# A change to a kernel

A Trainium2 kernel in raw Bass. Each change is traced through the code before it is run; then its result is given, and at the end why.

## The inputs

From the reference program:

~~~python
D_MODEL = 1024
BATCH = 1
SEQ = 256
DEPTH = 2
DEC_BATCH = 8
DEC_SEQ = 1
PAST_LEN = 2048
PAGE_SIZE = 128
MIX_WIDTH = D_MODEL
HG_WIDTH = 3 * D_MODEL // 8
HG_DK = 64
HG_DV = 64
HG_HEADS = HG_WIDTH // HG_DV
RET_WIDTH = 3 * D_MODEL // 8
RET_DV = 64
RET_HEADS = RET_WIDTH // RET_DV
RET_DK = RET_DV // 2
RET_QK = RET_HEADS * RET_DK
S5_WIDTH = MIX_WIDTH - HG_WIDTH - RET_WIDTH
S5_GROUP = 16
S5_GROUPS = S5_WIDTH // S5_GROUP
S5_STATE = 64
D_FF = 4 * D_MODEL
IN_WIDTH = 4 * HG_WIDTH + 2 * RET_QK + 2 * RET_WIDTH + S5_WIDTH
CHUNK = 16
ROPE_BASE = 10000.0
EPS = 1e-5
ALPHA = (2.0 * DEPTH) ** 0.25
BETA = (8.0 * DEPTH) ** -0.25
kernel_name = "hymba_hgrn2_retnet_s5_deepnorm_step"
~~~

The reference program's inputs, by name, type and shape:

~~~text
x_prompt: float32 [1, 256, 1024]
x_sample: float32 [8, 1, 1024]
state_hgrn: float32 [2, 8, 6, 64, 64]
state_ret: float32 [2, 8, 6, 32, 64]
state_s5_re: float32 [2, 8, 16, 64]
state_s5_im: float32 [2, 8, 16, 64]
w_in: float32 [2, 1024, 2944]
hgrn_lb_logits: float32 [2, 384]
hgrn_norm_w: float32 [2, 64]
ret_norm_w: float32 [2, 384]
s5_log_dt: float32 [2, 16]
s5_a_re: float32 [2, 16, 64]
s5_a_im: float32 [2, 16, 64]
s5_b_re: float32 [2, 16, 64, 16]
s5_b_im: float32 [2, 16, 64, 16]
s5_c_re: float32 [2, 16, 16, 64]
s5_c_im: float32 [2, 16, 16, 64]
s5_d: float32 [2, 256]
s5_glu_w: float32 [2, 256, 256]
s5_glu_b: float32 [2, 256]
w_out: float32 [2, 1024, 1024]
ln1_w: float32 [2, 1024]
ln1_b: float32 [2, 1024]
w_up: float32 [2, 1024, 4096]
w_down: float32 [2, 4096, 1024]
ln2_w: float32 [2, 1024]
ln2_b: float32 [2, 1024]
~~~

## The kernel

This version passes the check below. Parts that the changes do not touch are left out, as marked.

~~~python
from contextlib import ExitStack
import numpy as np
import concourse.bass as bass
from concourse import mybir
ALU = mybir.AluOpType
ACT = mybir.ActivationFunctionType
F32 = mybir.dt.float32
F32R = mybir.dt.float32r
U8 = mybir.dt.uint8
DEPTH = 2
D_MODEL = 1024
SEQ = 256
NSAMP = 8
PAST_LEN = 2048
T = SEQ + NSAMP
KT = D_MODEL // 128
# ... lines 17 to 21 left out
FF_TILES = 32
# ... lines 23 to 30 left out
SU, HF, HQ, HI, RQ, RK, RV, HGT, RG = 0, 2, 5, 8, 11, 13, 15, 18, 21
# ... lines 32 to 35 left out
UP_B = DOWN_A + 2 * KT
DOWN_B = UP_B + FF_TILES // 2
N_CHUNKS = DOWN_B + 2 * KT
# ... lines 39 to 53 left out
PV = {}
_at = 0
for _name, _n in (("log_dt", 8), ("a_re", 8), ("a_im", 8), ("d", 2), ("glu_b", 2), ("hg_norm", 1), ("ret_norm", 3),
                  ("ln1_w", 8), ("ln1_b", 8), ("ln2_w", 8), ("ln2_b", 8), ("logits", 3)):
# ... lines 58 to 62 left out
for _name, _n in (("ident", 128), ("head_mean", 128), ("model_mean", 128), ("cos", T), ("sin", T),
                  ("decay", HEADS * 256), ("k_decay", 512), ("gamma", 2), ("eps", 1), ("pair_sum", 2), ("quad_sum", 4), ("steps", S5_CHUNKS)):
# ... lines 65 to 69 left out
def _plan(step, *names, layers=range(DEPTH)):
    for layer in layers:
        PLAN[layer][step] += names
# ... lines 73 to 89 left out
for _l in range(DEPTH):
# ... lines 91 to 101 left out
    _plan((18, 10)[_l], ("glu", 0), ("glu", 1), layers=(_l,))
    _plan(15 + _s, ("hg_far", 0), ("hg_far", 1), layers=(_l,))
    _plan(16, ("tr_rk", 0), ("tr_rk", 1), ("ret_score", 0), ("ret_score", 1), layers=(_l,))
    _plan(16 + _s, ("tr_hkd", 0), ("tr_hkd", 1), layers=(_l,))
    _plan(17, ("ret_score", 2), ("ret_score", 3), layers=(_l,))
    _plan(18, ("tr_rv_sample",), ("tr_rk_sample",), ("tr_rv", 0), ("tr_rv", 1), ("ret_score", 4), ("ret_score", 5), layers=(_l,))
    _plan(17 + _s, ("hg_o_sample",), ("hg_o", 0), ("hg_o", 1), ("hg_o", 2), ("hg_state",), layers=(_l,))
    _plan(19 + _s, ("hg_ms",), layers=(_l,))
    if _l:
        _plan(21, ("hg_rs", 0), ("hg_rs", 1), ("hg_rs", 2), layers=(_l,))
_plan(20, ("ret_kv", 0), ("ret_kv", 1), ("ret_o", 0), ("ret_o", 1), ("ret_o", 2), ("ret_state",))
_plan(21, ("ret_o_sample",))
# ... lines 114 to 121 stand in the diff
_plan(OUT0 + 7, ("ln1_mu", 3), ("ln1_sq", 3))
BEHIND_SEVEN = 4
_plan(UP_A, *[(_n, _k) for _k in range(4, KT) for _n in ("ln1_mu", "ln1_sq")])
# ... lines 125 to 133 stand in the diff
BY_ROW_TILE = ("hg_level", "hg_far", "ret_score")
UNITS_DONE = {}
for _at in UNIT_ORDER:
# ... lines 137 to 142 stand in the diff
          y_out, hg_p_out, rt_p_out, s5_p_out, hg_s_out, rt_s_out, s5_s_out):
    with ExitStack() as ctx:
        def sb(name, shape, dt=F32):
            return ctx.enter_context(nc.sbuf_tensor(name, shape, dt))
        def sem(name):
            return ctx.enter_context(nc.semaphore(name))
# ... lines 149 to 151 left out
        a_high = sb("a_high", [128, KT, T], F32R)
        a_low = sb("a_low", [128, KT, T], F32R)
        X1 = sb("X1", [128, KT, T])
# ... lines 155 to 175 left out
        with ExitStack() as residual_stream:
            X = residual_stream.enter_context(nc.sbuf_tensor("X", [128, KT, T], F32))
            with ExitStack() as mixers:
                def msb(name, shape, dt=F32):
                    return mixers.enter_context(nc.sbuf_tensor(name, shape, dt))
# ... lines 181 to 189 left out
        with ExitStack() as mlp:
            def fsb(name, shape, dt=F32):
                return mlp.enter_context(nc.sbuf_tensor(name, shape, dt))
# ... lines 193 to 228 left out
        sq0 = flat(KT * T, KT * T + T)
        sq_r = flat(KT * T + T, KT * T + 2 * T)
        ln1_shift, ln1_d, ln1_rs = (late[:, 4874 + T * i:4874 + T * i + T] for i in range(3))
        pre_high = [pre_a[:, k, :] for k in range(KT)]
        pre_low = [pre_a[:, KT, :], pre_a[:, KT + 1, :]] + [pre_x[:, WIDE * i:WIDE * i + WIDE] for i in range(KT - 2)]
        sq = flat(0, KT * T).rearrange("p (a b) -> p a b", a=KT)
        def cv(name):
            a, n = CV[name]
            return consts[:, a:a + n]
        def pv(l, name):
            a, n = PV[name]
            return vecs[:, l, a:a + n]
# ... lines 241 to 265 left out
        unit_done = sem("unit_done")
# ... lines 267 to 289 left out
        rsd_ready = sem("rsd_ready")
        hrs_ready = sem("hrs_ready")
        rrs_ready = sem("rrs_ready")
# ... lines 293 to 299 stand in the diff
        xsq_ready = sem("xsq_ready")
        columns_ready = sem("columns_ready")
        prehigh_ready = sem("prehigh_ready")
# ... lines 303 to 306 left out
        sums_ready = sem("sums_ready")
        linear_ready = sem("linear_ready")
        linear_relu = sem("linear_relu")
# ... lines 310 to 316 stand in the diff
        stp_ready = sem("stp_ready")
        dve_step = sem("dve_step")
        par_ready = sem("par_ready")
# ... lines 320 to 340 left out
        gelarg_ready = sem("gelarg_ready")
        gelu_done = sem("gelu_done")
        glu_done = sem("glu_done")
# ... lines 344 to 353 stand in the diff
        s5fin_ready = sem("s5fin_ready")
        cleared = sem("cleared")
        outs = {n: sem("stored_" + n) for n in ("y", "hg_p", "rt_p", "s5_p", "hg_s", "rt_s", "s5_s")}
# ... lines 357 to 359 left out
        def wait_unit(eng, l, name):
# ... lines 361 to 363 left out
            elif name[0] == "hg_far":
# ... lines 365 to 367 left out
            else:
                eng.wait_ge(unit_done, UNITS_DONE[l, name])
        def bank(l, name):
            return mix_bank[unit_index(l, name) % MIX_BANKS]
# ... lines 372 to 378 left out
        def dense_tile(eng, l, c):
            eng.wait_ge(chunk_done, l * N_CHUNKS + c + 1)
# ... lines 381 to 384 left out
        def _(sp):
            sp.dma_start(vecs[:, :, :], vectors).then_inc(vecs_loaded, 16)
            for n in range(DEPTH * N_CHUNKS):
                if n == 2:
                    sp.wait_ge(x_loaded[3], 16)
# ... lines 390 to 398 stand in the diff
                pool.dma_start(S_hg[:, :, :, :], state_hg[l]).then_inc(states_loaded, 16)
                pool.dma_start(S_rt[:, :, :, :], state_rt[l]).then_inc(states_loaded, 16)
            def own_block(l, i):
# ... lines 402 to 406 left out
                elif i == 5:
                    wait_unit(pool, l, ("tr_hkd", 1))
                elif l:
                    wait_unit(pool, l - 1, ("ret_kv", 1))
                src = vs_tok[:, i // 3, 128 * (i % 3):128 * (i % 3) + 128]
# ... lines 412 to 427 left out
            for l in range(DEPTH):
# ... lines 429 to 431 left out
                else:
                    pool.wait_ge(chunk_done, l * N_CHUNKS)
                    pool.memset(level_space, 0.0).then_inc(cleared, 1)
                for k in range(N_IN):
                    if k > 2:
                        pool.wait_ge(chunk_done, l * N_CHUNKS + k - 2)
# ... lines 438 to 444 left out
                    if k == (21, 18)[l]:
                        pool.wait_ge(shg_ready, 3 * l + 3)
                        pool.dma_start(hg_s_out[l], S_hg[:, :, :, :]).then_inc(outs["hg_s"], 16)
                        pool.wait_ge(s5fin_ready, 2 * l + 2)
                        pool.dma_start(s5_p_out[l], s5fin[:, :, :]).then_inc(outs["s5_p"], 16)
                        pool.dma_start(s5_s_out[l], s5xs[:, :, :, :]).then_inc(outs["s5_s"], 16)
                pool.wait_ge(srt_ready, 2 * l + 2)
                pool.dma_start(rt_s_out[l], S_rt[:, :, :, :]).then_inc(outs["rt_s"], 16)
# ... lines 453 to 458 stand in the diff
                    pool.dma_start(mats[:, :], matrices[l + 1]).then_inc(mats_loaded, 16)
                    pool.wait_ge(outs["hg_s"], 16 * (l + 1))
                    pool.wait_ge(outs["rt_s"], 16 * (l + 1))
# ... lines 462 to 467 stand in the diff
        def _(pe):
            def unit(l, name):
                g = unit_index(l, name)
                need(pe, unit_free[g % MIX_BANKS], g // MIX_BANKS)
                return mix_bank[g % MIX_BANKS]
            def s5_tab_in(l, u):
# ... lines 474 to 476 left out
                b = unit(l, u)
# ... lines 478 to 480 left out
                mm.then_inc(unit_done, 1)
            def s5_tab_near(l, u):
# ... lines 483 to 492 left out
                mm.then_inc(unit_done, 1)
            def s5_sel(l, u):
# ... lines 495 to 500 left out
                mm.then_inc(unit_done, 1)
            def s5_in(l, u):
# ... lines 503 to 511 left out
                mm.then_inc(unit_done, 1)
            def s5_in_sample(l, u):
# ... lines 514 to 520 left out
                mm.then_inc(unit_done, 1)
            def s5_out(l, u):
# ... lines 523 to 537 left out
            def s5_out_sample(l, u):
# ... lines 539 to 545 left out
                mm.then_inc(unit_done, 1)
            def transposes(l, u, src, rows, cols):
# ... lines 548 to 550 left out
                mm.then_inc(unit_done, 1)
# ... lines 552 to 596 left out
            def hg_level(l, u):
# ... lines 598 to 604 left out
                for f in range(3):
                    for t in range(2):
                        for i in range(4 if r < PACKED_LEVELS else 2 if r == 5 else 1):
                            to = BLOCK * i if r < PACKED_LEVELS else 64 * i
# ... lines 609 to 636 left out
            def hg_kv(l, u):
# ... lines 638 to 644 left out
                mm.then_inc(unit_done, 1)
            def ret_kv(l, u):
# ... lines 647 to 649 left out
                for h in range(4 * i, min(4 * i + 4, HEADS)):
# ... lines 651 to 654 left out
                    if h in (3, 5):
                        mm.then_inc(unit_done, 1)
            def hg_o(l, u):
# ... lines 658 to 670 left out
                mm.then_inc(unit_done, 1)
            def hg_o_sample(l, u):
# ... lines 673 to 678 left out
                mm.then_inc(unit_done, 1)
            def ret_o_sample(l, u):
# ... lines 681 to 686 left out
                mm.then_inc(unit_done, 1)
# ... lines 688 to 699 left out
            def ret_state(l, u):
# ... lines 701 to 709 left out
                mm.then_inc(unit_done, 1)
            def ret_o(l, u):
# ... lines 712 to 722 left out
                mm.then_inc(unit_done, 1)
            def glu(l, u):
# ... lines 725 to 728 left out
                mm.then_inc(unit_done, 1)
            def head_mean(l, u, src):
                b = unit(l, u)
                pe.matmul(b[:, 0:T], cv("head_mean"), src, start=True, stop=True).then_inc(unit_done, 1)
            def head_power(l, u, w):
# ... lines 734 to 737 left out
                mm.then_inc(unit_done, 1)
            def head_spread(l, u, w):
# ... lines 740 to 745 left out
                mm.then_inc(unit_done, 1)
# ... lines 747 to 749 left out
            def hg_rs(l, u):
# ... lines 751 to 755 left out
            def ret_var(l, u):
                pe.wait_ge(rsq_ready, 3 * l + 3)
                head_power(l, u, 1)
# ... lines 759 to 776 stand in the diff
                pe.wait_ge(ready, n)
                mm = pe.matmul(b[:, 0:T], cv("model_mean"), src[:, k, :], start=(k == first), stop=(k == last))
                if k == last:
                    mm.then_inc(unit_done, 1)
            def ln1_shift_(l, u):
                partial_mean(l, u, xraw_ready, 4 * l + u[1] + 1, X1, 0, 1)
            def ln1_mu(l, u):
# ... lines 784 to 798 stand in the diff
                bnk = stream_bank[g % STREAM_BANKS]
                first = c < DOWN_A or (UP_B <= c < DOWN_B) or (c - DOWN_A) % 2 == 0
                last = c < DOWN_A or (UP_B <= c < DOWN_B) or (c - DOWN_A) % 2 == 1
# ... lines 802 to 805 left out
                down = DOWN_A <= c < UP_B or c >= DOWN_B
                width = WIDE if UP_A <= c < DOWN_A else T
                for kk in kks:
                    if down:
                        k = kk + (0 if first else 8)
                        xh, xl = h_high[:, k, :], h_low[:, k, :]
                        if c in (DOWN_A, DOWN_A + 1, DOWN_B, DOWN_B + 1):
                            pe.wait_ge(h_ready, 32 * l + (FF_HALF if c >= DOWN_B else 0) + k + 1)
# ... lines 814 to 818 left out
                    else:
                        k = MIX_ORDER[kk] if OUT0 <= c < UP_A else kk
                        xh, xl = a_high[:, k, :], a_low[:, k, :]
                        if c in (0, OUT0, UP_B):
                            pe.wait_ge(a_ready, 24 * l + 8 * (0, OUT0, UP_B).index(c) + kk + 1)
# ... lines 824 to 855 left out
        def _(act):
            def tile(l, c):
                return dense_tile(act, l, c)
            def got(l, name):
                wait_unit(act, l, name)
                return bank(l, name), unit_freed(l, name)
            def copied(s, n, freed):
                act.wait_ge(s, n)
                act.sem_inc(freed, 1)
            def split_high(n):
# ... lines 866 to 870 left out
                act.activation(w_high[:, n % SPLIT_SLOTS, :], w_raw[:, n % RAW_SLOTS, :], ACT.Copy).then_inc(high_ready, 1)
            def s5_dt(l):
                act.activation(par[:, 0, :], pv(l, "log_dt"), ACT.Exp).then_inc(act_params, 1)
# ... lines 874 to 879 left out
            def table_copies(l, lx, part):
                if part == 0:
                    for t in range(4):
                        b, fu = got(l, ("s5_tab_in", lx, t))
                        act.activation(tab_in[:, 2 * t:2 * t + 2, :, :], b[:, :].rearrange("p (j r n) -> p j r n", j=2, r=2), ACT.Copy).then_inc(tab_ready, 1)
                        copied(tab_ready, 12 * lx + t + 1, fu)
                else:
                    for h in range(2):
                        b, fu = got(l, ("s5_tab_near", lx, h))
                        bv = b[:, :].rearrange("p (j n) -> p j n", j=4)
                        for i in range(S5_STEP):
                            rows = slice(32 * i, 32 * i + 32)
                            act.activation(s5_near[rows, 4 * h:4 * h + 4, 32 * i:128], bv[rows, :, 32 * i:128], ACT.Copy).then_inc(tab_ready, 1)
                        copied(tab_ready, 12 * lx + 4 * h + 8, fu)
            def near_top(l, r):
                n = 32 if r == 5 else 64
                for h in range(2):
                    b, fu = got(l, ("hg_level", r, h))
                    bv = b[:, 0:6 * n].rearrange("p (f t c) -> p f t c", f=HG_FT, t=2)
                    for at in (0, 64) if r == 5 else (0,):
                        act.activation(near[at:at + n, h, :, :, at + n:at + 2 * n], bv[at:at + n, :, :, :], ACT.Copy).then_inc(near_top_ready, 1)
                    copied(near_top_ready, 10 * l + (2 * h + 2 if r == 5 else 9 + h), fu)
            def near_unpack(l):
                act.wait_ge(near_ready, 10 * l + 10)
                for i in range(4):
                    rows = slice(BLOCK * i, BLOCK * i + BLOCK)
                    act.activation(near[rows, :, :, :, BLOCK * i:BLOCK * i + BLOCK],
                                   near_packed[rows, :, :, :].rearrange("p h (f t) c -> p h f t c", t=2), ACT.Copy).then_inc(near_top_ready, 1)
            def gate_sigmoid(l, i):
                p, _ = tile(l, HGT + i)
                act.activation(gates[:, i, :], p, ACT.Sigmoid).then_inc(gsig_ready, 1)
            def mixer_work(l, c):
                if HF < c <= HF + 3:
# ... lines 913 to 916 left out
                    act.activation(sig_n[:, i, :], p, ACT.Sigmoid, scale=-1.0).then_inc(sig_ready, 1)
# ... lines 918 to 987 left out
                if c == (19, 11)[l]:
                    for m in range(2):
                        b, fu = got(l, ("glu", m))
                        act.activation(gel[:, m, :], b[:, 0:T], ACT.Sigmoid, bias=pv(l, "glu_b")[:, m:m + 1]).then_inc(gel_ready, 1)
                        copied(gel_ready, 3 * l + m + 2, fu)
                if c == 16 + s:
                    for h in range(2):
                        b, fu = got(l, ("hg_far", h))
                        act.activation(far[:, h, :, :], b[:, 0:384].rearrange("p (a b) -> p a b", a=3), ACT.Copy).then_inc(far_ready, 1)
                        copied(far_ready, 2 * l + h + 1, fu)
                if c == 17 + s:
                    for t in range(2):
                        b, fu = got(l, ("tr_hkd", t))
                        act.activation(kt_hg[:, t, :], b[:, 0:384], ACT.Copy).then_inc(kt_ready, 1)
                        copied(kt_ready, 2 * l + t + 1, fu)
                if c == 18 + s:
                    b, fu = got(l, ("hg_o_sample",))
                    pv_ = b[:, 0:24].rearrange("p (f b h) -> p f b h", f=3, b=4)
                    for h in range(2):
                        for bb in range(2):
                            dst = MIX[64 * h:64 * h + 64, 0:3, SEQ:T].rearrange("p f (b c) -> p f b c", c=2)[:, :, :, bb]
                            act.activation(dst, pv_[64 * bb:64 * bb + 64, :, :, h], ACT.Copy).then_inc(ohg_copied, 1)
                    copied(ohg_copied, 7 * l + 4, fu)
                    for ft in range(3):
                        b, fu = got(l, ("hg_o", ft))
                        act.activation(MIX[:, ft, 0:SEQ], b[:, 0:SEQ], ACT.Copy).then_inc(ohg_copied, 1)
                        copied(ohg_copied, 7 * l + 4 + ft + 1, fu)
                        act.activation(head_sq[:, ft, :], MIX[:, ft, :], ACT.Square).then_inc(hsq_ready, 1)
                    b, fu = got(l, ("hg_state",))
                    if l:
                        act.wait_ge(outs["hg_p"], 16 * l)
                        act.wait_ge(outs["rt_p"], 16 * l)
                    act.activation(st_p[:, 0:3, :], b[:, 0:192].rearrange("p (a b) -> p a b", a=3), ACT.Copy).then_inc(stp_ready, 1)
                    copied(stp_ready, 3 * l + 1, fu)
                if c == 19:
                    b, fu = got(l, ("tr_rv_sample",))
                    act.activation(vs_tok[:, 1, :], b[0:NSAMP, 0:384], ACT.Copy).then_inc(vs_ready, 1)
                    copied(vs_ready, 2 * l + 2, fu)
                    b, fu = got(l, ("tr_rk_sample",))
                    act.activation(kr_tok, b[0:NSAMP, 0:256], ACT.Copy).then_inc(ks_ready, 1)
                    copied(ks_ready, 2 * l + 2, fu)
                    for t in range(2):
                        b, fu = got(l, ("tr_rv", t))
                        act.activation(V_tok[:, t, 1, :], b[:, 0:384], ACT.Copy).then_inc(vtok_ready, 1)
# ... lines 1032 to 1034 left out
                if c == 21:
                    for ft in range(3):
                        b, fu = got(l, ("ret_o", ft))
                        act.activation(MIX[:, 3 + ft, 0:SEQ], b[:, 0:SEQ], ACT.Copy).then_inc(ort_copied, 1)
                        copied(ort_copied, 11 * l + ft + 1, fu)
                    b, fu = got(l, ("ret_state",))
                    act.activation(st_p[:, 3, :], b[:, 0:64], ACT.Copy).then_inc(stp_ready, 1)
                    act.activation(st_p[0:64, 4, :], b[0:64, 64:128], ACT.Copy).then_inc(stp_ready, 1)
                    copied(stp_ready, 3 * l + 3, fu)
                if c == 22:
                    b, fu = got(l, ("ret_o_sample",))
                    pq = b[:, 0:32].rearrange("p (i b h) -> p i b h", i=2, b=4)
                    for hp in range(2):
                        for bb in range(2):
                            dst = MIX[64 * hp:64 * hp + 64, 3:6, SEQ:T].rearrange("p f (b c) -> p f b c", c=2)[:, :, :, bb]
                            src = pq[64 * bb:64 * bb + 64, :, :, :]
                            act.activation(dst[:, 0:2, :], src[:, 0, :, hp::2].rearrange("p b h -> p h b"), ACT.Copy).then_inc(ort_copied, 1)
                            act.activation(dst[:, 2, :], src[:, 1, :, hp], ACT.Copy).then_inc(ort_copied, 1)
                    copied(ort_copied, 11 * l + 11, fu)
                if c == 23:
                    for ft in range(3):
                        act.wait_ge(orc_ready, 3 * l + ft + 1)
                        act.activation(head_sq[:, 3 + ft, :], MIX[:, 3 + ft, :], ACT.Square).then_inc(rsq_ready, 1)
            def head_root(l, name, w, ready):
                b, fu = got(l, name)
                act.activation(head_sd[:, w, 0:2, :], b[:, 0:12].rearrange("p (t h) -> p t h", t=2), ACT.Sqrt, scale=1.0 / 64, bias=cv("eps")).then_inc(ready, 1)
                act.activation(head_sd[0:NSAMP, w, 2, :], b[0:NSAMP, 12:18], ACT.Sqrt, scale=1.0 / 64, bias=cv("eps")[0:NSAMP]).then_inc(ready, 1)
                copied(ready, 2 * l + 2, fu)
            def split_a(l, m, ready, n):
                act.wait_ge(ready, n)
                act.activation(a_high[:, m, :], MIX[:, m, :], ACT.Copy).then_inc(ahigh_ready, 1)
            def mixer_end(l):
                act.wait_ge(chunk_done, l * N_CHUNKS + N_IN)
# ... lines 1068 to 1075 left out
            def ln1_columns(l):
                at, _ = PV["ln1_w"]
                act.activation(pre_a[:, 0:KT, T:WIDE].rearrange("p k j -> p j k"), vecs[:, l, at:at + 2 * KT].rearrange("p (j k) -> p j k", j=2), ACT.Copy).then_inc(columns_ready, 1)
            def ln1_scaled(l, m):
                act.wait_ge(xc_ready, 8 * l + m + 1)
                act.activation(pre_high[m][:, 0:T], X1[:, m, :], ACT.Copy, scale=pv(l, "ln1_w")[:, m:m + 1]).then_inc(prehigh_ready, 1)
            def ln1_square(l, m):
                act.activation(sq[:, m, :], X1[:, m, :], ACT.Square).then_inc(xsq_ready, 1)
            def ln1_mean(l):
                b, fu = got(l, ("ln1_mu",))
                act.activation(ln1_d, b[:, 0:T], ACT.Copy).then_inc(mean_ready, 1)
                act.activation(sq0, b[:, 0:T], ACT.Square).then_inc(mean_ready, 1)
                copied(mean_ready, 2 * l + 2, fu)
            def ln1_deviation(l):
                act.wait_ge(var_ready, l + 1)
                act.activation(sq0, sq_r, ACT.Sqrt, bias=cv("eps")).then_inc(deviation_ready, 1)
            def ln1_step(l, c):
                if c == OUT0 + 4:
                    b, fu = got(l, ("ln1_shift",))
                    act.activation(ln1_shift, b[:, 0:T], ACT.Copy, scale=float(KT / 2)).then_inc(shift_ready, 1)
# ... lines 1096 to 1103 left out
                if c == UP_A:
                    ln1_mean(l)
            def ln1_output(l, m):
                act.wait_ge(xn_ready, 8 * l + m + 1)
# ... lines 1108 to 1128 stand in the diff
                act.activation(row_sums[:, m % 2, :], stream_bank[g % STREAM_BANKS][:, T:WIDE], ACT.Copy).then_inc(sums_ready, 1)
            def linear_hidden(l, m):
                n = 16 * l + m
                act.wait_ge(linear_ready, n + 1)
                act.activation(relu[:, m % 2, :], relu[:, m % 2, :], ACT.Relu, scale=-1.0, bias=row_sums[:, m % 2, 1:2]).then_inc(linear_relu, 1)
# ... lines 1134 to 1136 left out
                act.activation(h_full[:, m % 2, :], relu[:, m % 2, :], ACT.Square).then_inc(linear_full, 1)
                act.wait_ge(linear_full, n + 1)
                act.activation(h_high[:, m, :], h_full[:, m % 2, :], ACT.Copy).then_inc(hhigh_ready, 1)
            def hidden(l, m):
# ... lines 1141 to 1148 left out
                act.activation(h_high[:, m % FF_HALF, :], h_full[:, m % 2, :], ACT.Copy).then_inc(hhigh_ready, 1)
            for m in range(0, KT, 2):
                act.dma_start(X[:, m:m + 2, :], xT[:, m:m + 2, :]).then_inc(x_loaded[m // 2], 16)
# ... lines 1152 to 1157 left out
            for m in range(KT):
                if m % 2 == 0:
                    act.wait_ge(x_loaded[m // 2], 16)
                act.activation(a_high[:, m, :], X[:, m, :], ACT.Copy).then_inc(ahigh_ready, 1)
            split_high(1)
            for l in range(DEPTH):
                for c in range(N_CHUNKS):
# ... lines 1165 to 1170 stand in the diff
                            mixer_end(l)
                    elif c <= UP_A:
                        ln1_step(l, c)
                    elif c <= DOWN_A:
# ... lines 1175 to 1187 left out
                    elif c < UP_B:
                        if c == DOWN_A + 1:
                            ln1_output(l, 0)
                        elif (c - DOWN_A) % 2 == 0:
                            ln1_output(l, (c - DOWN_A) // 2)
                        if c == DOWN_A + 11 and l + 1 < DEPTH:
# ... lines 1194 to 1199 stand in the diff
        @block.vector
        def _(dve):
            last = {"sem": None, "n": 0}
            count = {}
            def put(ins, s=None):
                s = dve_step if s is None else s
                count[s.name] = count.get(s.name, 0) + 1
                ins.then_inc(s, 1)
                last["sem"], last["n"] = s, count[s.name]
            def settle():
                dve.wait_ge(last["sem"], last["n"])
            def chain(ins, s=None):
                put(ins, s)
                settle()
            def free(s):
                settle()
                dve.sem_inc(s, 1)
            def got(l, name):
                wait_unit(dve, l, name)
                return bank(l, name), unit_freed(l, name)
            def tile(l, c):
                return dense_tile(dve, l, c)
            tt, ts, stt, cp = dve.tensor_tensor, dve.tensor_scalar, dve.scalar_tensor_tensor, dve.tensor_copy
# ... lines 1223 to 1230 left out
            def split_a(l, part, k, src, m):
                dve.wait_ge(ahigh_ready, 24 * l + 8 * part + k + 1)
                put(tt(a_low[:, m, :], src[:, m, :], a_high[:, m, :].bitcast(F32), ALU.subtract), a_ready)
            def s5_tables(l):
# ... lines 1235 to 1323 left out
                for d in range(S5_STEP):
                    src, dst = tab_out[:, :, :, d, :], tab_out[:, :, :, d + 1, :]
# ... lines 1326 to 1333 left out
                for i in range(S5_STEP - 1, 0, -1):
                    src, dst = s5_pow_in[l][:, :, :, i, :], s5_pow_in[l][:, :, :, i - 1, :]
# ... lines 1336 to 1515 left out
            def mixer_work(l, c):
# ... lines 1517 to 1580 left out
                if c == (23, 22)[l]:
                    settle()
                    put(tt(MIX[:, 0:3, :], MIX[:, 0:3, :], gates[:, 0:3, :], ALU.mult))
                    head_scale(l, "hg_rs", 0, hmix_ready)
            def mixer_end(l):
                for k in range(5):
                    split_a(l, 1, k, MIX, MIX_ORDER[k])
                output_gate(l, 5)
                dve.wait_ge(rsq_ready, 3 * l + 3)
                settle()
                put(tt(MIX[:, 3:6, :], MIX[:, 3:6, :], gates[:, 3:6, :], ALU.mult))
                head_inverse(l, 1, rsd_ready, rrs_ready)
                head_scale(l, "ret_rs", 1, rmix_ready)
                for k in range(5, KT):
# ... lines 1595 to 1600 stand in the diff
                    settle()
                    put(tt(X1[:, m, :], X[:, m, :], p, ALU.add), xc_ready)
                free(fr)
            def shift(l, m):
                put(tt(X1[:, m, :], X1[:, m, :], ln1_shift, ALU.subtract), xc_ready)
            def shifted_input(l, m):
                put(stt(X[:, m, :], X[:, m, :], ALPHA, ln1_shift, ALU.mult, ALU.subtract))
            def columns_low(l, ks):
                at, _ = PV["ln1_w"]
# ... lines 1610 to 1648 left out
            def linear(l, m):
                dve.wait_ge(sums_ready, 16 * l + m + 1)
                p, fr = tile(l, UP_A + m)
                put(stt(relu[:, m % 2, :], ln1_d, row_sums[:, m % 2, 0:1], p, ALU.mult, ALU.subtract))
                free(fr)
                if m == 0:
                    dve.wait_ge(deviation_ready, l + 1)
                    chain(dve.reciprocal(ln1_rs, sq0))
                put(tt(relu[:, m % 2, :], relu[:, m % 2, :], ln1_rs, ALU.mult), linear_ready)
            def ln1_scale(l, m):
                chain(tt(X1[:, m, :], X1[:, m, :], ln1_d, ALU.subtract))
# ... lines 1660 to 1667 stand in the diff
                put(stt(X[:, m, :], X1[:, m, :], ALPHA, p, ALU.mult, ALU.add))
                free(fr)
            def hidden(l, m):
                n = FF_HALF * l + m - FF_HALF
                dve.wait_ge(relu_ready, n + 1)
                put(tt(h_full[:, m % 2, :], relu[:, m % 2, :], relu[:, m % 2, :], ALU.mult), hfull_ready)
            def hidden_low(l, m):
# ... lines 1675 to 1697 stand in the diff
            chain(tt(low[:, 2, :], lg[0], low[:, 4, :], ALU.subtract))
            chain(tt(low[:, 3, :], lg[1], low[:, 4, :], ALU.subtract))
            first_table = s5_tables(0)
            def pieces(n):
                for _ in range(n):
# ... lines 1703 to 1705 left out
            for m in range(KT):
                split_a(0, 0, m, X, m)
# ... lines 1708 to 1719 left out
            for l in range(DEPTH):
                for c in range(N_CHUNKS):
# ... lines 1722 to 1743 left out
                    elif c < UP_B:
                        m = (c - DOWN_A) // 2
                        if (c - DOWN_A) % 2:
                            if m + 1 < KT:
                                ln1_scale(l, m + 1)
                            split_a(l, 2, m, X1, m)
                        else:
                            half_down(l, m - 1)
                    elif c <= DOWN_B:
                        if c == UP_B:
                            half_down(l, KT - 1)
# ... lines 1755 to 1762 stand in the diff
                        run(table)
                    if c == N_CHUNKS - 1:
                        residual_down(l, KT - 1)
# ... lines 1766 to 1785 left out
    def put(name, value):
        a, n = CV[name]
        c[:, a:a + n] = value
# ... lines 1789 to 1830 left out
    def put(name, value):
        at, n = PV[name]
        vec[:, :, at:at + n] = value
# ... lines 1834 to 1884 left out
~~~

## The check

Each version is built for the chip and then run in the instruction-level simulator with its race detector on. The run must end, and the outputs must be finite and agree with the reference within bounds. A version can fail by a data race, a semaphore race, a deadlock, NaN or inf, wrong values, a read of memory that it has not written, or a refusal by the build. The simulator fills memory that was never written with NaN and refuses most reads of bytes that still belong to an earlier tile.

## Change 1, to the kernel above

~~~diff
--- before.py
+++ after.py
@@ -114,8 +114,12 @@
 _plan(22, ("ret_mu", 0), ("ret_mu", 1), ("ret_mu", 2))
 _plan(22, ("hg_rs", 0), ("hg_rs", 1), ("hg_rs", 2), layers=(0,))
 _plan(OUT0, ("ret_var",), ("ret_rs", 0), ("ret_rs", 1), ("ret_rs", 2))
-for _k in range(KT - 2):
-    _plan(DOWN_B + 2 * _k + 3, ("ln_mu_part", _k))
+_plan(DOWN_B + 5, ("ln2_shift", 0), ("ln2_shift", 1))
+_plan(DOWN_B + 9, ("ln2_mu", 2), ("ln2_sq", 0), ("ln2_sq", 1), ("ln2_sq", 2))
+for _k in range(3, KT - 1):
+    _plan(DOWN_B + 2 * _k + 3, ("ln2_mu", _k))
+    _plan(min(DOWN_B + 2 * _k + 5, N_CHUNKS - 1), ("ln2_sq", _k))
+_plan(N_CHUNKS - 1, ("ln2_mu", KT - 1), ("ln2_sq", KT - 1))
 _plan(OUT0 + 2, ("ln1_shift", 0))
 _plan(OUT0 + 3, ("ln1_shift", 1))
 _plan(OUT0 + 6, ("ln1_sq", 0), ("ln1_sq", 1), ("ln1_mu", 2), ("ln1_sq", 2))
@@ -125,9 +129,10 @@
 for _l in range(DEPTH - 1):
     _plan(TABLES_AT, *[("s5_tab_in", _l + 1, _t) for _t in range(4)], layers=(_l,))
     _plan(TABLES_AT + 1, *[("s5_tab_near", _l + 1, _h) for _h in range(2)], layers=(_l,))
-_plan(N_CHUNKS - 1, ("ln2_mu",), ("ln2_var",))
-UNITS_OF = {"s5_out": lambda u: [], "ln_mu_part": lambda u: [], "ln1_shift": lambda u: [u[:1]] if u[1] == 0 else [],
-            "ln1_mu": lambda u: [u[:1]] if u[1] == 2 else [], "ln1_sq": lambda u: [u[:1]] if u[1] == 0 else [],
+UNITS_OF = {"s5_out": lambda u: [],
+            **{_n + "_shift": lambda u: [u[:1]] if u[1] == 0 else [] for _n in ("ln1", "ln2")},
+            **{_n + "_mu": lambda u: [u[:1]] if u[1] == 2 else [] for _n in ("ln1", "ln2")},
+            **{_n + "_sq": lambda u: [u[:1]] if u[1] == 0 else [] for _n in ("ln1", "ln2")},
             "hg_first": lambda u: [("hg_level", 0, h) for h in range(2)] if u[1] == 0 else []}
 UNIT_ORDER = [(_l, u) for _l in range(DEPTH) for c in range(N_CHUNKS) for u in PLAN[_l][c] for u in UNITS_OF.get(u[0], lambda u: [u])(u)]
 UNIT_AT = {u: n for n, u in enumerate(UNIT_ORDER)}
@@ -137,6 +142,7 @@
     if _at[1][0] not in BY_ROW_TILE:
         UNITS_DONE[_at] = len(UNITS_DONE) + 1
 MIX_BANKS = 4
+BY_POOL = 3
 BLOCK = 32
 PACKED_LEVELS = 5
 def build(nc, xT, weights, vectors, matrices, constants, level_masks, state_hg, state_rt, state_s5,
@@ -293,7 +299,6 @@
         gel_ready = sem("gel_ready")
         act_params = sem("act_params")
         softmax_exp = sem("softmax_exp")
-        lnsq_ready = sem("lnsq_ready")
         xraw_ready = sem("xraw_ready")
         shift_ready = sem("shift_ready")
         xc_ready = sem("xc_ready")
@@ -310,7 +315,18 @@
         linear_full = sem("linear_full")
         xn_ready = sem("xn_ready")
         x1_ready = sem("x1_ready")
-        lnsd_ready = sem("lnsd_ready")
+        raw2_ready = sem("raw2_ready")
+        shift2_ready = sem("shift2_ready")
+        xc2_ready = sem("xc2_ready")
+        xsq2_ready = sem("xsq2_ready")
+        mean2_ready = sem("mean2_ready")
+        mean2_copied = sem("mean2_copied")
+        var2_ready = sem("var2_ready")
+        deviation2_ready = sem("deviation2_ready")
+        pool_centred = sem("pool_centred")
+        scaled2_ready = sem("scaled2_ready")
+        x2_ready = sem("x2_ready")
+        y_ready = sem("y_ready")
         relu_ready = sem("relu_ready")
         hhigh_ready = sem("hhigh_ready")
         ahigh_ready = sem("ahigh_ready")
@@ -344,10 +360,6 @@
         orc_ready = sem("orc_ready")
         hmix_ready = sem("hmix_ready")
         rmix_ready = sem("rmix_ready")
-        res_ready = sem("res_ready")
-        lnc_ready = sem("lnc_ready")
-        lns_ready = sem("lns_ready")
-        ln_ready = sem("ln_ready")
         hfull_ready = sem("hfull_ready")
         h_ready = sem("h_ready")
         a_ready = sem("a_ready")
@@ -390,9 +402,10 @@
                 if n >= RAW_SLOTS:
                     wait_low(sp, n - RAW_SLOTS)
                 sp.dma_start(w_raw[:, n % RAW_SLOTS, :], weights[n // N_CHUNKS, n % N_CHUNKS]).then_inc(raw_loaded[n % RAW_SLOTS], 16)
-            sp.wait_ge(ln_ready, 8 * DEPTH)
-            sp.dma_start(y_out, X[:, :, :]).then_inc(outs["y"], 16)
-            sp.wait_ge(outs["y"], 16)
+            for m in range(0, KT, 2):
+                sp.wait_ge(y_ready, m + 2)
+                sp.dma_start(y_out[:, m:m + 2, :], X[:, m:m + 2, :]).then_inc(outs["y"], 16)
+            sp.wait_ge(outs["y"], 16 * KT // 2)
         @block.gpsimd
         def _(pool):
             def load_states(l):
@@ -453,6 +466,11 @@
                 pool.wait_ge(stp_ready, 3 * l + 3)
                 pool.dma_start(hg_p_out[l], st_p[:, 0:3, :]).then_inc(outs["hg_p"], 16)
                 pool.dma_start(rt_p_out[l], st_p[:, 3:5, :]).then_inc(outs["rt_p"], 16)
+                def centre():
+                    pool.wait_ge(mean2_copied, l + 1)
+                    for m in range(BY_POOL, KT):
+                        pool.wait_ge(xc2_ready, 8 * l + m + 1)
+                        pool.tensor_tensor(X[:, m, :], X[:, m, :], ln1_d, ALU.subtract).then_inc(pool_centred, 1)
                 if l + 1 < DEPTH:
                     wait_unit(pool, l, ("glu", 1))
                     pool.wait_ge(table_ready, l + 1)
@@ -462,6 +480,7 @@
                     pool.wait_ge(qshg_ready, l + 1)
                     pool.wait_ge(qsrt_ready, l + 1)
                     load_states(l + 1)
+                centre()
             for n in ("hg_p", "rt_p", "s5_p", "hg_s", "rt_s", "s5_s"):
                 pool.wait_ge(outs[n], 16 * DEPTH)
         @block.tensor
@@ -759,18 +778,6 @@
             def ret_rs(l, u):
                 pe.wait_ge(rrs_ready, 2 * l + 2)
                 head_spread(l, u, 1)
-            def ln_mu_part(l, u):
-                k = u[1]
-                b = unit(l, ("ln2_mu",)) if k == 0 else bank(l, ("ln2_mu",))
-                pe.wait_ge(res_ready, 8 * l + k + 1)
-                pe.matmul(b[:, 0:T], cv("model_mean"), X[:, k, :], start=(k == 0), stop=False)
-            def model_mean(l, u, ready, src):
-                mean = ready is res_ready
-                b = bank(l, u) if mean else unit(l, u)
-                for k in range(KT - 2 if mean else 0, KT):
-                    pe.wait_ge(ready, 8 * l + k + 1)
-                    mm = pe.matmul(b[:, 0:T], cv("model_mean"), src[:, k, :], start=(k == 0), stop=(k == KT - 1))
-                mm.then_inc(unit_done, 1)
             def partial_mean(l, u, ready, n, src, first, last):
                 name, k = u
                 b = unit(l, (name,)) if k == first else bank(l, (name,))
@@ -784,15 +791,17 @@
                 partial_mean(l, u, xc_ready, 8 * l + u[1] + 1, X1, 2, KT - 1)
             def ln1_sq(l, u):
                 partial_mean(l, u, xsq_ready, 8 * l + u[1] + 1, sq, 0, KT - 1)
+            def ln2_shift(l, u):
+                partial_mean(l, u, raw2_ready, 3 * l + u[1] + 1, X, 0, 1)
             def ln2_mu(l, u):
-                model_mean(l, u, res_ready, X)
-            def ln2_var(l, u):
-                model_mean(l, u, lnsq_ready, sq)
+                partial_mean(l, u, xc2_ready, 8 * l + u[1] + 1, X, 2, KT - 1)
+            def ln2_sq(l, u):
+                partial_mean(l, u, xsq2_ready, 8 * l + u[1] + 1, X1, 0, KT - 1)
             units = dict(s5_tab_in=s5_tab_in, s5_tab_near=s5_tab_near, s5_sel=s5_sel, s5_in=s5_in, s5_in_sample=s5_in_sample, s5_out=s5_out, s5_out_sample=s5_out_sample, tr_hi=tr_hi, tr_hi_sample=tr_hi_sample,
                          tr_rv=tr_rv, tr_rv_sample=tr_rv_sample, tr_hk_sample=tr_hk_sample, tr_rk_sample=tr_rk_sample, tr_rk=tr_rk, tr_hkd=tr_hkd,
                          hg_first=hg_first, hg_level=hg_level, hg_far=hg_far, hg_state=hg_state, hg_kv=hg_kv, ret_kv=ret_kv, hg_o=hg_o, hg_o_sample=hg_o_sample,
                          ret_o_sample=ret_o_sample, ret_score=ret_score, ret_state=ret_state, ret_o=ret_o, glu=glu, hg_ms=hg_ms, ret_mu=ret_mu,
-                         ret_var=ret_var, hg_rs=hg_rs, ret_rs=ret_rs, ln_mu_part=ln_mu_part, ln1_shift=ln1_shift_, ln1_mu=ln1_mu, ln1_sq=ln1_sq, ln2_mu=ln2_mu, ln2_var=ln2_var)
+                         ret_var=ret_var, hg_rs=hg_rs, ret_rs=ret_rs, ln1_shift=ln1_shift_, ln1_mu=ln1_mu, ln1_sq=ln1_sq, ln2_shift=ln2_shift, ln2_mu=ln2_mu, ln2_sq=ln2_sq)
             def dense(l, c, kks):
                 n = l * N_CHUNKS + c
                 g = l * N_TILES + tile_index(c)
@@ -1108,21 +1117,34 @@
                 act.activation(X1[:, m, :], X1[:, m, :], ACT.Identity, bias=pv(l, "ln1_b")[:, m:m + 1]).then_inc(x1_ready, 1)
                 act.wait_ge(x1_ready, 8 * l + m + 1)
                 act.activation(a_high[:, m, :], X1[:, m, :], ACT.Copy).then_inc(ahigh_ready, 1)
+            def ln2_square(l, m):
+                act.wait_ge(xc2_ready, 8 * l + m + 1)
+                act.activation(X1[:, m, :], X[:, m, :], ACT.Square).then_inc(xsq2_ready, 1)
+            def ln2_step(l, c):
+                k = c - DOWN_B
+                if k == 6:
+                    b, fu = got(l, ("ln2_shift",))
+                    act.activation(ln1_shift, b[:, 0:T], ACT.Copy, scale=float(KT / 2)).then_inc(shift2_ready, 1)
+                    copied(shift2_ready, l + 1, fu)
+                if k == 8:
+                    for m in range(3):
+                        ln2_square(l, m)
+                elif k > 8 and k % 2:
+                    ln2_square(l, (k - 3) // 2)
             def norm(l):
+                ln2_square(l, KT - 1)
+                b, _ = got(l, ("ln2_mu",))
+                act.activation(sq0, b[:, 0:T], ACT.Square).then_inc(mean2_ready, 1)
+                act.activation(ln1_d, b[:, 0:T], ACT.Copy).then_inc(mean2_copied, 1)
+                act.wait_ge(var2_ready, l + 1)
+                act.activation(sq0, sq_r, ACT.Sqrt, bias=cv("eps")).then_inc(deviation2_ready, 1)
                 for m in range(KT):
-                    act.wait_ge(lnc_ready, 8 * l + m + 1)
-                    act.activation(sq[:, m, :], X[:, m, :], ACT.Square).then_inc(lnsq_ready, 1)
-                b, fu = got(l, ("ln2_var",))
-                act.activation(sq[:, 0, :], b[:, 0:T], ACT.Sqrt, bias=cv("eps")).then_inc(lnsd_ready, 1)
-                copied(lnsd_ready, l + 1, fu)
-                for m in range(KT):
-                    n = 8 * l + m + 1
-                    act.wait_ge(lns_ready, n)
-                    act.activation(X[:, m, :], sq[:, m, :] if m else sq0, ACT.Identity, scale=pv(l, "ln2_w")[:, m:m + 1],
-                                   bias=pv(l, "ln2_b")[:, m:m + 1]).then_inc(ln_ready, 1)
-                    if l < DEPTH - 1:
-                        act.wait_ge(ln_ready, n)
-                        act.activation(a_high[:, m, :], X[:, m, :], ACT.Copy).then_inc(ahigh_ready, 1)
+                    act.wait_ge(scaled2_ready, 8 * l + m + 1)
+                    to, done = (a_high, ahigh_ready) if l + 1 < DEPTH else (X, y_ready)
+                    act.activation(to[:, m, :], X[:, m, :], ACT.Identity, bias=pv(l, "ln2_b")[:, m:m + 1]).then_inc(done, 1)
+            def ln2_output(l, m):
+                act.wait_ge(a_ready, 24 * (l + 1) + m + 1)
+                act.activation(X[:, m, :], X[:, m, :], ACT.Identity, bias=pv(l, "ln2_b")[:, m:m + 1]).then_inc(x2_ready, 1)
             def linear_sums(l, m):
                 act.wait_ge(chunk_done, l * N_CHUNKS + UP_A + m + 1)
                 g = l * N_TILES + tile_index(UP_A + m)
@@ -1165,6 +1187,9 @@
                     split_high(l * N_CHUNKS + c + AHEAD)
                     if c < N_IN:
                         mixer_work(l, c)
+                        if l and c in (1, 2, 3, 4):
+                            ln2_output(l - 1, 2 * c - 2)
+                            ln2_output(l - 1, 2 * c - 1)
                         if l == 0 and c == ROT_AT:
                             s5_rot(0)
                         if c == N_IN - 1:
@@ -1194,6 +1219,8 @@
                             s5_rot(l + 1)
                     elif UP_B < c <= DOWN_B:
                         hidden(l, c - 1 - UP_B + FF_HALF)
+                    if c > DOWN_B:
+                        ln2_step(l, c)
                     if c in (TABLES_AT + 1, TABLES_AT + 2) and l + 1 < DEPTH:
                         table_copies(l, l + 1, c - TABLES_AT - 1)
                 norm(l)
@@ -1595,6 +1622,8 @@
                     split_a(l, 1, k, MIX, MIX_ORDER[k])
             def residual(l, m):
                 p, fr = tile(l, OUT0 + m)
+                if l and m == 0:
+                    dve.wait_ge(x2_ready, 8 * l)
                 if m < 4:
                     put(stt(X1[:, m, :], X[:, m, :], ALPHA, p, ALU.mult, ALU.add), xraw_ready)
                 else:
@@ -1660,8 +1689,24 @@
                 put(stt(X1[:, m, :], X1[:, m, :], pv(l, "ln1_w")[:, m:m + 1], ln1_rs, ALU.mult, ALU.mult), xn_ready)
             def residual_down(l, m):
                 p, fr = tile(l, DOWN_B + 2 * m + 1)
-                put(tt(X[:, m, :], X[:, m, :], p, ALU.add), res_ready)
+                put(tt(X[:, m, :], X[:, m, :], p, ALU.add), raw2_ready if m < 3 else xc2_ready)
                 free(fr)
+            def ln2_shifted(l, m, s=None):
+                put(tt(X[:, m, :], X[:, m, :], ln1_shift, ALU.subtract), s)
+            def ln2_step(l, c):
+                k = c - DOWN_B
+                if k % 2 == 0:
+                    residual_down(l, k // 2 - 1)
+                if k == 7:
+                    dve.wait_ge(shift2_ready, l + 1)
+                    for m in range(3):
+                        ln2_shifted(l, m, xc2_ready)
+                    ln2_shifted(l, 3)
+                    settle()
+                if k == 9:
+                    for m in range(4, KT):
+                        ln2_shifted(l, m)
+                    settle()
             def half_down(l, m):
                 p, fr = tile(l, DOWN_A + 2 * m + 1)
                 dve.wait_ge(x1_ready, 8 * l + m + 1)
@@ -1675,23 +1720,32 @@
                 dve.wait_ge(hhigh_ready, 32 * l + m + 1)
                 put(tt(h_low[:, m % FF_HALF, :], h_full[:, m % 2, :], h_high[:, m % FF_HALF, :].bitcast(F32), ALU.subtract), h_ready)
             def norm(l):
-                b, fu = got(l, ("ln2_mu",))
-                for m in range(KT):
-                    put(tt(X[:, m, :], X[:, m, :], b[:, 0:T], ALU.subtract), lnc_ready)
+                mu, fu = got(l, ("ln2_mu",))
+                def centred(m):
+                    put(tt(X[:, m, :], X[:, m, :], mu[:, 0:T], ALU.subtract))
+                centred(0)
+                ms, fs = got(l, ("ln2_sq",))
+                dve.wait_ge(mean2_ready, l + 1)
+                put(tt(sq_r, ms[:, 0:T], sq0, ALU.subtract), var2_ready)
+                free(fs)
+                for m in range(1, BY_POOL):
+                    centred(m)
+                dve.wait_ge(mean2_copied, l + 1)
                 free(fu)
-                dve.wait_ge(lnsd_ready, l + 1)
-                chain(dve.reciprocal(sq_r, sq[:, 0, :]))
+                dve.wait_ge(deviation2_ready, l + 1)
+                chain(dve.reciprocal(sq_r, sq0))
                 def scaled(m):
-                    put(tt(sq[:, m, :] if m else sq0, X[:, m, :], sq_r, ALU.mult), lns_ready)
+                    if m >= BY_POOL:
+                        dve.wait_ge(pool_centred, (KT - BY_POOL) * l + m - BY_POOL + 1)
+                    put(stt(X[:, m, :], X[:, m, :], pv(l, "ln2_w")[:, m:m + 1], sq_r, ALU.mult, ALU.mult), scaled2_ready)
                 scaled(0)
                 scaled(1)
                 for m in range(KT):
                     if m + 2 < KT:
                         scaled(m + 2)
                     if l + 1 < DEPTH:
-                        split_a(l + 1, 0, m, X, m)
-                if l == DEPTH - 1:
-                    settle()
+                        dve.wait_ge(ahigh_ready, 24 * (l + 1) + m + 1)
+                        put(stt(a_low[:, m, :], X[:, m, :], pv(l, "ln2_b")[:, m:m + 1], a_high[:, m, :].bitcast(F32), ALU.add, ALU.subtract), a_ready)
             dve.wait_ge(vecs_loaded, 16)
             lg = [pv(l, "logits") for l in range(DEPTH)]
             chain(tt(low[:, 4, :], lg[0], lg[1], ALU.max))
@@ -1755,8 +1809,8 @@
                         else:
                             hidden(l, c - 1 - UP_B + FF_HALF)
                             hidden_low(l, c - 1 - UP_B + FF_HALF)
-                    elif (c - DOWN_B) % 2 == 0:
-                        residual_down(l, (c - DOWN_B) // 2 - 1)
+                    else:
+                        ln2_step(l, c)
                     if c in TABLE_PIECES:
                         next(table, None)
                     if c == TABLES_AT:
~~~

### Trace

1. Hunks in order.
- Plan: `ln_mu_part` and `ln2_var` give way to `ln2_shift`, `ln2_mu`, `ln2_sq` units at DOWN_B+5 to N_CHUNKS-1 = DOWN_B+15; `UNITS_OF` gives each one `mix_bank` slot; `BY_POOL = 3`.
- Semaphores: six removed, twelve added.
- SP: y is stored in four DMAs gated by `y_ready`.
- Pool: `centre()` subtracts `ln1_d` from X[3..7].
- PE: the ln2 units use `partial_mean` on X and X1.
- ACT: `ln2_square` writes X1; `ln2_step` writes `ln1_shift`; `norm` writes `sq0`, `ln1_d`, `a_high` or X; `ln2_output` adds the bias to X in the next layer.
- DVE: `residual` waits `x2_ready`; `residual_down` splits its semaphore; `ln2_shifted` is new; `norm` is rewritten.

2. Counts per layer, with k = c - DOWN_B.
- `raw2_ready`: m=0,1,2 at k=2,4,6, 3 a layer. PE waits `3 * l + u[1] + 1`, 1 and 2 in layer 0, 4 and 5 in layer 1.
- `xc2_ready`: 1..3 from `ln2_shifted` at k=7, then `residual_down` m=3..6 at k=8,10,12,14 and m=7 at k=15, total 8, so value 8l+m+1 marks tile m.
- `xsq2_ready`: m=0..2 at k=8, `(k - 3) // 2` = 3,4,5,6 at k=9,11,13,15, m=7 in `norm`, total 8 in order.
- `ahigh_ready` and `a_ready` keep 8 from `norm`; `pool_centred` 5; SP waits `y_ready` 2,4,6,8 and `16 * KT // 2` = 64 for four DMAs.
All counts agree with their waits.

3. Arithmetic. `model_mean` over tiles 0,1 times `KT / 2` = 4 is the mean s of those two tiles. Tiles 0,1 minus s then sum to zero, so `ln2_mu` over tiles 2..7 is the full shifted mean. Tiles 3..7 are shifted before their residual: tile 3 at k=7 (residual k=8), tiles 4..7 at k=9 (first residual k=10). `half_down` wrote them before DOWN_B. `sq_r = ms - sq0` is E[x²] - mean², and `stt` applies w and 1/σ, the bias follows. The algebra holds.

4. Can the new units deadlock? Units planned at c are mostly consumed at c+1 in the printed code (`ln1_shift` 1 at OUT0+3, ACT at OUT0+4).
- `ln2_shift` 1 at k=5 needs residual m=1, DVE k=4, chunk k=3: earlier.
- `ln2_mu` 2 and `ln2_sq` 0..2 at k=9 need DVE k=7 and ACT k=8, which need ACT k=6.
- `ln2_mu` 3 at k=9 needs chunk k=7; `ln2_sq` 6 at min(17,15) = 15 needs ACT k=15.
- `ln2_mu` 7 at k=15 needs chunk k=15 itself. The removed `_plan(N_CHUNKS - 1, ("ln2_mu",), ...)` waited on `res_ready` 8l+8 at that step, so units there follow the chunk.
The bank releases pair up: `copied(shift2_ready, ...)`, `free(fs)`, `free(fu)`. Allocation order and completion order are both shift, mu, sq, since ("ln2_mu", 7) precedes ("ln2_sq", 7). No cycle appears; `split_high`'s waits are left out.

5. Do ACT and DVE meet on the `ln2_mu` bank? ACT `norm`: `b, _ = got(l, ("ln2_mu",))`, then Square and Copy read `b[:, 0:T]`. DVE `norm`: `mu, fu = got(l, ("ln2_mu",))`, then `centred(0)` reads `mu[:, 0:T]` with no further wait. Both are released by the same `unit_done` value, and both read all 128 partitions of one bank. `mean2_ready` is waited only after `centred(0)`, and `mean2_copied` only after `centred(1)` and `centred(2)`, so the Copy also overlaps those. The Trainium skill, PSUM — Partial Sum Buffer, states that a ScalarE read with a VectorE read of one bank and quadrant at once raises a collision on the chip, reads against reads included. The removed code had DVE alone on `ln2_mu` and ACT alone on `ln2_var`, so this pairing is new. Whether the race detector counts two reads as a conflict, the Trainium skill does not say. The suspicion stays open.

6. Is `ln2_shifted` at k=7 ordered after the residual writes? `residual_down` ends in `free(fr)`, whose `settle()` waits on `raw2_ready`, so X[0..2] are complete. PE's reads of X[0,1] finish before `shift2_ready` (unit_done, then ACT copy), which DVE waits on. X[2] is not read by the shift unit. The `settle()` after `ln2_shifted(l, 3)` precedes residual m=3; the one at k=9 precedes m=4. Closed.

7. Overwrites of ln1 buffers. `ln2_square` overwrites X1[m], last read by `half_down` and `split_a` on DVE, earlier than the `xc2_ready` it waits on and behind later `settle()` calls. `ln1_shift` is rewritten at k=6 after a chain PE, `raw2_ready`, DVE, long after its ln1 readers. `ln1_d` and `sq0` follow the same chain. The bytes behind `late` and `flat` are defined in left-out lines; no alias with `h_high` can be tested.

8. Does centring overwrite X[m] while it is still read? `centred(0)` follows `ln2_mu` completion, whose PE stream waited `xsq2_ready` 7 before it (("ln2_sq", 6) is planned ahead of ("ln2_mu", 7)), so squares 0..6 and PE reads of X[2..7] are done. Pool's tile 7: `mean2_copied` comes from an ACT instruction issued after `ln2_square(l, 7)`, with no wait on `xsq2_ready` 8l+8 between. The PSUM page states ScalarE's queue is strict FIFO for issue; the ordering rests on a later completion of that queue implying the earlier read, the pattern `copied` also relies on. Low risk. Pool operands are all SBUF fp32, legal, and tiles are disjoint.

9. `sq0` and `sq_r`. Square writes `sq0`; DVE reads it after `mean2_ready`; Sqrt rewrites it after `var2_ready`. `reciprocal(sq_r, sq0)` waits `deviation2_ready`, after the Sqrt read of `sq_r`; `chain` settles before `scaled(0)`. `centred(1)`, `centred(2)` precede that reciprocal, and `scaled` writes those tiles after its settle. The subtraction has one PSUM input. Ordered.

10. Deferred bias. In layer 0 ACT writes `a_high = X + b`; DVE waits `ahigh_ready` 24+m+1 and forms `a_low`. `ln2_output` waits `a_ready` 24+m+1 before changing X; c=1..4 covers m=0..7, `x2_ready` reaches 8, and `residual(1, 0)` waits 8. `shifted_input` is called in left-out lines, so its place relative to that wait is not visible; the removed `ln_ready` ordering reached it through `split_a`, which is gone. In layer 1 X is final at `y_ready`. Next-layer X1 writes follow `free(fs)`.

11. Weighing. Counts, algebra and liveness close. Two items remain: the unordered ACT and DVE reads of the `ln2_mu` bank (step 5), present on every schedule in both layers, and the unseen position of `shifted_input` (step 10). The first rests on printed lines: nothing separates `centred(0)` from the Square and Copy, and a PSUM bank conflict is a listed failure. The forecast is a bank conflict in layer 0's `norm`, with a pass likely if two reads are tolerated.

Verdict before the run: it fails with a data race (chance of passing: 42 in 100).

### Result

The version failed with a data race.

~~~text
PsumBankConflict: PSUM bank conflict (core 0): Activation READ(mix3) and the earlier DVE READ(mix3) both use PSUM bank 6, partitions 0-31, and nothing orders them: the earlier instruction is DVE instruction #621 and engine Activation is only synchronized with DVE instructions through #620.
Prior Instruction I-10949 : DVE TensorTensor wait:S[unit_done]>=62 out=[dt.float32@X_set:[[2112, 128], [1, 264]]] in=[dt.float32@X_set:[[2112, 128], [1, 264]], dt.float32@mix3_set:[[512, 128], [1, 264]]] op=AluOpType.subtract  update:S[dve_step]++1
Current Instruction I-8626 : ACT Activation wait:S[unit_done]>=62 out=[dt.float32@scratch_set+2112:[[8448, 128], [1, 264]]] in=[dt.float32@mix3_set:[[512, 128], [1, 264]], 0, 1, 0] func=ActivationFunctionType.Square  update:S[mean2_ready]++1
~~~

## Trying a fix

Step 5 found this: DVE #621 is `centred(0)` and the ACT instruction is the Square, both released by `unit_done` 62 onto `mix3`, bank 6. A repair must order all three DVE reads after the Square and the Copy; `mean2_copied` already marks that point.

~~~diff
--- before.py
+++ after.py
@@ -1724,12 +1724,11 @@
                 def centred(m):
                     put(tt(X[:, m, :], X[:, m, :], mu[:, 0:T], ALU.subtract))
-                centred(0)
                 ms, fs = got(l, ("ln2_sq",))
                 dve.wait_ge(mean2_ready, l + 1)
                 put(tt(sq_r, ms[:, 0:T], sq0, ALU.subtract), var2_ready)
                 free(fs)
-                for m in range(1, BY_POOL):
+                dve.wait_ge(mean2_copied, l + 1)
+                for m in range(BY_POOL):
                     centred(m)
-                dve.wait_ge(mean2_copied, l + 1)
                 free(fu)
                 dve.wait_ge(deviation2_ready, l + 1)
~~~

ACT now reads the bank alone until `mean2_copied`, and DVE reads it only afterwards, before `free(fu)` settles and releases it. The Copy precedes ACT's wait on `var2_ready`, so no cycle forms, and no count or buffer changes. The `ln2_sq` bank has DVE as its only printed reader. What remains is a fault hidden behind this one: the bytes behind `late`, or the place of `shifted_input`. Passing is likely. Chance of passing: 80 in 100.

The patched version passed the check.

The run confirms that the bank conflict is gone and shows no second fault; on a chip the patched version was not run. The patch cures the fault: `centred(0)` can no longer run beside the Square or the Copy, and `centred(1)` and `centred(2)`, which already waited for the Square through `mean2_ready`, can no longer run beside the Copy. "must order all three DVE reads after the Square and the Copy" is too narrow: ACT waiting until DVE had read would also separate them.

## Why change 1 failed

The rule is that two engines may not access one PSUM bank and quadrant at once, reads included. The check applies it, and the Trainium skill, PSUM — Partial Sum Buffer, states it for the chip: a collision error and mostly wrong data for the readers. One semaphore value releases both reads, so a chip would likely be harmed (not run). Before the change, DVE alone read the `ln2_mu` bank.

The trace in hindsight. Step 5 decided it, and step 11 ranked it first. Two clauses of the trace are false. Step 8 says that `copied` relies on a later completion implying an earlier read, but `copied` waits for the count that the bank reads themselves raise. Step 11 calls a PSUM bank conflict a listed failure, but the check's list does not name one; the result counts it as a data race. Neither clause changes the forecast, and the counts of step 2 hold when recounted. The message settles step 5's open doubt: the detector counts two reads as a conflict. Two other doubts stand unchanged in the patched version and the simulator accepts them: Pool's tile 7 after `ln2_square(l, KT - 1)` (step 8) and the place of `shifted_input` (step 10). That settles nothing for the chip. Steps 4 (`split_high`), 7 (aliases of `late` and `flat`) and 10 rested on left-out lines; step 8 rested on an assumed ScalarE completion order.

To carry over. When a change gives a PSUM bank a reader on a second engine, check that a semaphore orders the two readers against each other, since a shared wait on the matmul's semaphore does not. ScalarE and VectorE reads of one bank and quadrant at the same time collide even though both only read, and even when they read different columns.
